# A change to a kernel

A Trainium2 kernel in raw Bass. Each change is traced through the code before it is run; then its result is given, and at the end why.

## The inputs

From the reference program:

~~~python
D_MODEL = 1024
BATCH = 1
SEQ = 256
DEPTH = 2
A_QK_DIM = 64
A_V_DIM = 2 * A_QK_DIM
A_WIDTH = D_MODEL // 2
A_HEADS = A_WIDTH // A_V_DIM
Q_BLOCK = 128
ROPE_THETA = 10000.0
POOL_WINDOWS = (2, 4, 8, 16)
B_WIDTH = D_MODEL // 2
POOL_GROUP = B_WIDTH // len(POOL_WINDOWS)
AB_IN = 3 * A_WIDTH + B_WIDTH
C_DIM = 128
C_HEADS = D_MODEL // C_DIM
C_IN = 4 * D_MODEL
CHUNK = 64
D_FF = ((8 * D_MODEL // 3 + 255) // 256) * 256
ALPHA = (2 * DEPTH) ** 0.25
BETA = (8 * DEPTH) ** -0.25
LN_EPS = 1e-5
N_AB = (DEPTH + 1) // 2
N_C = DEPTH // 2
kernel_name = "diffattn_pool_hgrn2_macaron_deepnorm"
_drawn_inputs = setup_inputs
def setup_inputs(seed: int = 0) -> dict:
    key = jax.random.key(seed)
    ks = jax.random.split(key, 20)
    def n(k, shape, s):
        return jax.random.normal(k, shape, jnp.float32) * s
    x = n(ks[0], (BATCH, SEQ, D_MODEL), 1.0)
    offsets = jax.random.randint(ks[1], (BATCH, 1), 0, 4096, dtype=jnp.int32)
    positions = offsets + jnp.arange(SEQ, dtype=jnp.int32)[None, :]
    return {
        "x": x,
        "positions": positions,
        "ln_gain": 1.0 + n(ks[2], (DEPTH, 3, D_MODEL), 0.05),
        "ln_bias": n(ks[3], (DEPTH, 3, D_MODEL), 0.02),
        "ffn1_w_in": n(ks[4], (DEPTH, D_MODEL, 2 * D_FF), D_MODEL ** -0.5),
        "ffn1_w_out": n(ks[5], (DEPTH, D_FF, D_MODEL), BETA * D_FF ** -0.5),
        "ffn2_w_in": n(ks[6], (DEPTH, D_MODEL, 2 * D_FF), D_MODEL ** -0.5),
        "ffn2_w_out": n(ks[7], (DEPTH, D_FF, D_MODEL), BETA * D_FF ** -0.5),
        "ab_w_in": n(ks[8], (N_AB, D_MODEL, AB_IN), D_MODEL ** -0.5),
        "ab_w_o": n(ks[9], (N_AB, A_WIDTH + B_WIDTH, D_MODEL), BETA * (A_WIDTH + B_WIDTH) ** -0.5),
        "diff_lambda": n(ks[10], (N_AB, 4, A_QK_DIM), 0.1),
        "diff_subln": 1.0 + n(ks[11], (N_AB, A_V_DIM), 0.05),
        "pool_w": n(ks[12], (N_AB, len(POOL_WINDOWS), POOL_GROUP, POOL_GROUP), POOL_GROUP ** -0.5),
        "pool_scale": 1.0 + n(ks[13], (N_AB, B_WIDTH), 0.1),
        "c_w_in": n(ks[14], (N_C, D_MODEL, C_IN), D_MODEL ** -0.5),
        "c_w_o": n(ks[15], (N_C, D_MODEL, D_MODEL), BETA * D_MODEL ** -0.5),
        "c_norm": 1.0 + n(ks[16], (N_C, C_DIM), 0.05),
        "hgrn_gamma": n(ks[17], (DEPTH, D_MODEL), 0.1),
    }
def setup_inputs(seed=0):
    import zlib
    import numpy as np
    out = dict(_drawn_inputs(seed))
    spreads = {}
    factors = {'diff_subln': 5.021, 'pool_scale': 2.676, 'c_norm': 5.266, 'hgrn_gamma': 8.0}
    for name, (base, spread) in spreads.items():
        noise = np.random.default_rng([zlib.crc32(name.encode()), seed]).standard_normal(out[name].shape)
        drawn = base * np.exp(spread * noise) if base else spread * noise
        out[name] = __import__('jax').numpy.asarray(drawn.astype(out[name].dtype))
    for name, factor in factors.items():
        out[name] = (out[name] * factor).astype(out[name].dtype)
    return out
~~~

## The kernel

This version passes the check below. Parts that the changes do not touch are left out, as marked.

~~~python
from contextlib import ExitStack
import concourse.bass as bass
from concourse import mybir
ALU = mybir.AluOpType
ACT = mybir.ActivationFunctionType
AX = mybir.AxisListType
F32 = mybir.dt.float32
F32R = mybir.dt.float32r
I32 = mybir.dt.int32
U8 = mybir.dt.uint8
P = 128
D = 1024
SEQ = 256
TT = SEQ // P
KB = D // P
# ... lines 16 to 23 left out
RAW = 3
RING = 6
# ... lines 26 to 43 left out
ORDER = ("F0", "AB", "F1", "F2", "C", "F3")
def build(nc, x, positions, ln_gain, ln_bias, ffn1_w_in, ffn1_w_out, ffn2_w_in, ffn2_w_out, ab_w_in, ab_w_o,
          diff_lambda, diff_subln, pool_w, pool_scale, c_w_in, c_w_o, c_norm, hgrn_gamma, consts, out):
    with ExitStack() as ctx:
        def sb(name, shape, dt=F32):
            return ctx.enter_context(nc.sbuf_tensor(name, shape, dt))
        def sem(name):
            return ctx.enter_context(nc.semaphore(name))
# ... lines 52 to 54 left out
        x_tok = sb("x_tok", [P, TT, D])
        xT_hi = sb("xT_hi", [P, KB, SEQ], F32R)
        xT_lo = sb("xT_lo", [P, KB, SEQ], F32R)
# ... lines 58 to 82 left out
        pair = [psum[:, 2 * i:2 * i + 2] for i in (0, 2, 1, 3)]
        Y = [bank[0:2], bank[2:4]]
        G = bank[4:6]
        T = bank[6:8]
        raw_landed = [sem(f"raw_landed{i}") for i in range(RAW)]
        hi_ready, lo_ready, unit_used = sem("hi_ready"), sem("lo_ready"), sem("unit_used")
        x_landed, const_landed, gb_landed = sem("x_landed"), sem("const_landed"), sem("gb_landed")
        chunk_done = [sem(f"chunk_done{t}") for t in range(TT)]
        silu_ready, hid_ready, hidT_done, hidT_hi, hidT_lo = (
            sem("silu_ready"), sem("hid_ready"), sem("hidT_done"), sem("hidT_hi_ready"), sem("hidT_lo_ready"))
        y_done, var_ready, rstd_ready, x_ready = sem("y_done"), sem("var_ready"), sem("rstd_ready"), sem("x_ready")
        gb_used = sem("gb_used")
        xT_done, xT_hi_ready, xT_lo_ready = sem("xT_done"), sem("xT_hi_ready"), sem("xT_lo_ready")
        dve_step, act_step, pool_step = sem("dve_step"), sem("act_step"), sem("pool_step")
        out_stored = sem("out_stored")
        S = {n: sem(n) for n in (
# ... lines 99 to 102 left out
            "c_tables_landed", "gamma_landed", "gamma_used", "lb_arg", "lb_exp", "lb_ready", "sig_ready", "f_ready",
            "logf_ready", "logf_hi", "logf_lo", "q_ready", "val_ready", "gate_ready", "c_tab_ready",
            "c_kqT_done", "c_kqT_ready", "gate_sig", "expo_done", "expo_ready", "fac_ready", "lvl_done", "sc_ready",
            "klT_done", "klT_ready", "st_done", "st_ready", "co_done", "co_copied", "c_ssq", "c_rms", "c_on",
            "c_oT_done", "c_oT_hi", "c_oT_lo", "c_half_done")}
# ... lines 108 to 114 left out
        for name, n in (("F0", FFN_UNITS), ("AB", 2 * len(AB_CHUNKS) + 4), ("F1", FFN_UNITS), ("F2", FFN_UNITS),
# ... lines 116 to 120 left out
        AHEAD = 3
        FFN = {"F0": (0, ffn1_w_in, ffn1_w_out), "F1": (0, ffn2_w_in, ffn2_w_out),
               "F2": (1, ffn1_w_in, ffn1_w_out), "F3": (1, ffn2_w_in, ffn2_w_out)}
        NORMS = {"F0": (0, 0.5 / ALPHA), "AB": (1, 1.0 / ALPHA), "F1": (2, 0.5 / ALPHA),
                 "F2": (3, 0.5 / ALPHA), "C": (4, 1.0 / ALPHA), "F3": (5, 0.5 / ALPHA)}
        SILUS = {"F0": 0, "F1": 1, "F2": 2, "F3": 3}
        BEFORE_C = "F2" if "C" in ORDER else None
# ... lines 128 to 197 left out
        gam = region(1536, 2, D)
        lb_tmp = region(7168, D)
# ... lines 200 to 203 left out
        def _(sp):
# ... lines 205 to 259 left out
            for t in range(TT):
                for h in range(2):
                    sp.wait_ge(x_ready, 4 * len(ORDER) - 3 + 2 * t + h)
                    sp.dma_start(out[0, t * P:(t + 1) * P, h * 512:(h + 1) * 512],
                                 x_tok[:, t, h * 512:(h + 1) * 512]).then_inc(out_stored, 16)
            sp.wait_ge(out_stored, 16 * 4)
        @block.scalar
        def _(act):
            steps = [0]
            def step(ins):
                steps[0] += 1
                ins.then_inc(act_step, 1)
                act.wait_ge(act_step, steps[0])
            def split_hi(n, i=None):
                slot, use = n % RAW, n // RAW
                if n >= N_UNITS:
                    return
                if i is None:
                    act.wait_ge(raw_landed[slot], 32 * (use + 1))
# ... lines 279 to 281 left out
                else:
                    used, value, per_iteration = used_by[n - RING]
                    act.wait_ge(raw_landed[slot], i * (32 * RING // RAW) + 32 * (use + 1))
                    act.wait_ge(used, i * per_iteration + value)
                nc.scalar.copy(w_hi[:, n % RING], raw[:, slot]).then_inc(hi_ready, 1)
# ... lines 287 to 297 left out
            def ffn(name, m):
# ... lines 299 to 302 left out
                ffn_silu(name, 0, 0, G[0])
                xT_split(m, 1)
                act.wait_ge(hid_ready, hid + 1)
                ffn_silu(name, 0, 1, G[1])
                split_hi(s0 + 4)
                ffn_silu(name, 1, 0, G[0])
# ... lines 309 to 311 left out
                ffn_silu(name, 1, 1, G[1])
# ... lines 313 to 315 left out
                if name == BEFORE_AB:
                    act.wait_ge(S["ang_ready"], 1)
                    nc.scalar.activation(sincos, ang[:, 4:6].rearrange("p a (t f) -> p a t f", t=TT), ACT.Sin
# ... lines 319 to 327 stand in the diff
                        for t in range(TT):
                            split_hi(n + t, i)
# ... lines 330 to 335 stand in the diff
                    ffn_silu(name, t, c, G[t])
                    if t == 0:
                        split_hi(n + 1)
# ... lines 339 to 343 left out
            def mix_ab(m):
# ... lines 345 to 347 left out
                split_hi(s0 + AHEAD)
                xT_split(m, 1)
                for n in range(1, 4):
                    split_hi(s0 + AHEAD + n)
                split_hi(s0 + AHEAD + 4)
                act.wait_ge(chunk_done[0], k + 3)
                nc.scalar.copy(v_tok[:, 0], G[0]).then_inc(S["v_ready"], 1)
# ... lines 355 to 359 left out
                split_hi(s0 + AHEAD + 5)
                act.wait_ge(chunk_done[1], k + 3)
                nc.scalar.copy(v_tok[:, 1], G[1]).then_inc(S["v_ready"], 1)
                exps(0)
                exps(1)
                split_hi(s0 + AHEAD + 6)
# ... lines 366 to 368 left out
                split_hi(s0 + AHEAD + 7)
# ... lines 370 to 393 left out
            def exps(it):
# ... lines 395 to 398 left out
                for c in range(2):
                    for h in range(2):
                        ins = nc.scalar.activation(probs[t][:, c, h], score[t][:, c, h], ACT.Exp,
# ... lines 402 to 404 left out
            def u_copy(t):
                act.wait_ge(chunk_done[t], CHUNKS_BEFORE["AB"] + 4)
                nc.scalar.copy(u_tok[:, t], G[t]).then_inc(S["u_ready"], 1)
# ... lines 408 to 420 left out
            def mix_c(m):
# ... lines 422 to 424 left out
                for g in range(GROUPS):
                    par = g % 2
                    for slot, (j, t) in enumerate(SLOTS[g]):
                        split_hi(s0 + AHEAD + 4 * g + slot)
                        if g == 0 and slot == 0:
                            xT_split(m, 1)
                        if g == 0 and slot == 3:
                            log_decay(g)
                        act.wait_ge(chunk_done[t], k + 2 * g + j + 1)
                        src = G[j] if g == 0 else G[t]
# ... lines 435 to 440 left out
                        else:
                            if g == 0:
                                act.wait_ge(S["lb_ready"], 1)
                            if g >= 2:
                                act.wait_ge(S["c_on"], 4 * (g - 1))
# ... lines 446 to 457 stand in the diff
                                head_kqT(hd + 1)
                            head_exp(hd)
                            if hd:
                                head_squares(hd - 1)
                        else:
# ... lines 463 to 473 stand in the diff
                head_squares(6)
                head_state(7)
                head_squares(7)
                oT_split(3)
                split_hi(s0 + AHEAD + 19)
            def log_decay(g):
                par = g % 2
                act.wait_ge(S["f_ready"], 2 * g + 2)
                step(nc.scalar.activation(logf, logf, ACT.Ln))
                if g >= 2:
                    act.wait_ge(S["expo_done"], 4 * (g - 1))
                nc.scalar.copy(hT_hi[:, par].rearrange("p (t f) -> p t f", t=TT), logf).then_inc(S["logf_hi"], 1)
            def head_kqT(hd):
                act.wait_ge(S["c_kqT_done"], hd + 1)
                if hd >= 2:
                    act.wait_ge(S["lvl_done"], 2 * hd - 2)
                nc.scalar.copy(kqT[:, hd % 2].rearrange("p a f -> p (a f)"), bank[0]).then_inc(S["c_kqT_ready"], 1)
            def head_exp(hd):
                act.wait_ge(S["expo_done"], 2 * hd + 2)
                if hd:
                    act.wait_ge(S["co_done"], hd)
                for b in range(2):
                    nc.scalar.activation(fac[:, 4 * b:4 * b + 4].rearrange("p l t f -> p t l f"),
                                         levels_both[:, :, b].rearrange("p t (l f) -> p t l f", l=4), ACT.Exp
                                         ).then_inc(S["expo_ready"], 1)
            def head_state(hd):
# ... lines 500 to 502 left out
                nc.scalar.copy(state, bank[0][:, 0:P]).then_inc(S["st_ready"], 1)
            def head_squares(hd):
                act.wait_ge(S["co_done"], hd + 1)
                for t in range(TT):
                    col = 2 * (hd % 2) + t
                    nc.scalar.activation(bank[1][:, (2 + t) * P:(3 + t) * P], bank[1][:, t * P:(t + 1) * P],
                                         ACT.Square, accum_out=ssq[:, 0, col:col + 1]).then_inc(S["c_ssq"], 1)
            def oT_split(p):
                act.wait_ge(S["c_oT_done"], p + 1)
                nc.scalar.activation(xT_hi[:, 2 * p:2 * p + 2].rearrange("p h f -> p (h f)"), bank[0], ACT.Copy,
                                     scale=cols[:, 1:2]).then_inc(S["c_oT_hi"], 1)
            act.dma_start(ident[:], consts[:, C_ID:C_ID + P]).then_inc(const_landed, 16)
            for t in range(TT):
                act.dma_start(x_tok[:, t], x[0, t * P:(t + 1) * P]).then_inc(x_landed, 16)
            split_hi(0)
            split_hi(1)
            xT_split(0, 0)
            split_hi(2)
            for m, name in enumerate(ORDER):
                if name == "AB":
                    mix_ab(m)
                elif name == "C":
# ... lines 525 to 528 left out
        def _(dve):
            steps = [0]
            def step(ins):
                steps[0] += 1
                ins.then_inc(dve_step, 1)
                dve.wait_ge(dve_step, steps[0])
            def split_lo(n, i=None):
                if n >= N_UNITS:
                    return
                dve.wait_ge(hi_ready, n + 1 if i is None else i * RING + (n + 1))
                nc.vector.tensor_tensor(w_lo[:, n % RING], raw[:, n % RAW], w_hi[:, n % RING].bitcast(F32),
                                        ALU.subtract).then_inc(lo_ready, 1)
            def xT_split(m, t):
                for h in range(2):
                    dve.wait_ge(xT_hi_ready, 4 * m + 2 * t + h + 1)
                    dst = (slice(None), slice(4 * h, 4 * h + 4), slice(t * P, (t + 1) * P))
                    nc.vector.tensor_tensor(xT_lo[dst], T[h].rearrange("p (k f) -> p k f", k=4),
                                            xT_hi[dst].bitcast(F32), ALU.subtract).then_inc(xT_lo_ready, 1)
            def norm_stats(name, t):
# ... lines 548 to 550 left out
                for h in range(2):
                    xs = x_tok[:, t, h * 512:(h + 1) * 512]
                    step(nc.vector.scalar_tensor_tensor(out=xs, in0=y[t][h], scalar=factor, in1=xs,
                                                        op0=ALU.mult, op1=ALU.add))
                    step(nc.vector.bn_stats(stats[:, t, h], xs))
                nc.vector.bn_aggr(mv[:, t], stats[:, t].rearrange("p a b -> p (a b)")).then_inc(var_ready, 1)
            def norm_gain(name, t):
                n = NORMS[name][0]
                dve.wait_ge(var_ready, 2 * n + t + 1)
                dve.wait_ge(gb_landed, 32 * (n + 1))
                for h in range(2):
                    xs = x_tok[:, t, h * 512:(h + 1) * 512]
                    ins = nc.vector.scalar_tensor_tensor(out=xs, in0=xs, scalar=mv[:, t, 0:1],
                                                         in1=ln_gb[:, 0, h * 512:(h + 1) * 512],
                                                         op0=ALU.subtract, op1=ALU.mult)
                step(ins)
            def norm_scale(name, t):
                n = NORMS[name][0]
                dve.wait_ge(rstd_ready, 2 * n + t + 1)
                for h in range(2):
                    xs = x_tok[:, t, h * 512:(h + 1) * 512]
                    nc.vector.scalar_tensor_tensor(out=xs, in0=xs, scalar=rstd[:, t:t + 1],
                                                   in1=ln_gb[:, 1, h * 512:(h + 1) * 512],
                                                   op0=ALU.mult, op1=ALU.add).then_inc(x_ready, 1)
# ... lines 575 to 578 left out
            def ffn_hidden(name, t, g, nth, hid):
                dve.wait_ge(silu_ready, nth + (2 * SILUS[name] * NC + 1))
                nc.vector.tensor_tensor(hid, g[:, FC:2 * FC], ffn_tok[:, 0, t], ALU.mult).then_inc(hid_ready, 1)
# ... lines 582 to 585 left out
            def ffn(name, m):
# ... lines 587 to 590 left out
                else:
                    split_lo(s0 + 3)
                ffn_hidden(name, 0, G[0], 0, ffn_tok[:, 1, 0])
                if m:
                    split_lo(s0 + 3)
# ... lines 596 to 615 stand in the diff
                        for t in range(TT):
                            split_lo(n + t, i)
                            ffn_hidden(name, t, G[t], c * 2 + t, ffn_tok[:, 1, t])
                        split_lo(n + 2, i)
                        ffn_hidT(name, c, par)
# ... lines 621 to 626 stand in the diff
                        norm_stats(name, 0)
                    ffn_hidden(name, t, G[t], c * 2 + t, ffn_tok[:, 1, t])
                    if t:
                        norm_gain(name, 0)
                    else:
                        split_lo(n + 1)
# ... lines 633 to 635 left out
                    if t == 0:
                        split_lo(n + 2)
                        split_lo(n + 3)
                norm_scale(name, 0)
            def rope_tables():
                dve.wait_ge(S["ab_tables_landed"], 16 * 5)
                step(nc.vector.tensor_copy(pos_f[:], pos_i[:]))
                a3 = ang[:, 0].rearrange("p (t f) -> p t f", t=TT)
                for t in range(TT):
                    step(nc.vector.tensor_scalar(a3[:, t], invf, pos_f[:, t:t + 1], None, ALU.mult))
                step(nc.vector.tensor_scalar(ang[:, 1], ang[:, 0], 0.15915494309189535, ROUND, ALU.mult, ALU.add))
                step(nc.vector.tensor_scalar(ang[:, 2], ang[:, 1], ROUND, None, ALU.subtract))
                src = ang[:, 0]
                for part in (TWO_PI_1, TWO_PI_2, TWO_PI_3):
                    step(nc.vector.scalar_tensor_tensor(out=ang[:, 3], in0=ang[:, 2], scalar=-part, in1=src,
                                                        op0=ALU.mult, op1=ALU.add))
                    src = ang[:, 3]
                step(nc.vector.tensor_scalar(ang[:, 4], ang[:, 3], 3.1415925, -3.1415925, ALU.min, ALU.max))
                step(nc.vector.tensor_scalar(ang[:, 1], ang[:, 4], -1.0, None, ALU.mult))
                step(nc.vector.tensor_tensor(ang[:, 1], ang[:, 1], ang[:, 4], ALU.max))
                nc.vector.tensor_scalar(ang[:, 5], ang[:, 1], -1.0, 1.5707963267948966, ALU.mult, ALU.add
                                        ).then_inc(S["ang_ready"], 1)
                for a in range(2):
                    ins = nc.vector.tensor_tensor_reduce(out=ang[:, 2], in0=lamv[:, 2 * a], in1=lamv[:, 2 * a + 1],
                                                         scale=1.0, scalar=0.0, op0=ALU.mult, op1=ALU.add,
                                                         accum_out=lam[:, a:a + 1])
                    if a == 0:
                        step(ins)
                    else:
                        ins.then_inc(S["lam_prod"], 1)
            def head_constants():
                dve.wait_ge(S["lam_exp"], 1)
                step(nc.vector.tensor_tensor(lam[:, 4:5], lam[:, 3:4], lam[:, 2:3], ALU.subtract))
                step(nc.vector.tensor_scalar(lam[:, 5:6], lam[:, 4:5], LAMBDA_INIT, None, ALU.subtract))
                step(nc.vector.tensor_scalar(cols[:, 0:1], cols[:, 0:1], (1.0 - LAMBDA_INIT) * P ** 0.5, None, ALU.mult))
            def rope(i, t):
# ... lines 672 to 676 left out
                cs = sincos[:, 1, t].unsqueeze(1).to_broadcast([P, 8, 32])
# ... lines 678 to 685 left out
                nc.vector.tensor_tensor(o[:, :, 1], o[:, :, 1], tmp[:, :, 1], ALU.add).then_inc(S["rope_done"], 1)
            def mix_ab(m):
# ... lines 688 to 712 left out
                for g in range(4):
                    dve.wait_ge(S["poolT_hi"], 2 * (g // 2) + 2)
                    nc.vector.scalar_tensor_tensor(
                        out=xT_lo[:, 4 + g], in0=bank[4 + g // 2][:, (g % 2) * SEQ:(g % 2 + 1) * SEQ],
                        scalar=cols[:, 2 + g:3 + g], in1=xT_hi[:, 4 + g].bitcast(F32),
                        op0=ALU.mult, op1=ALU.subtract).then_inc(S["poolT_lo"], 1)
                split_lo(s0 + AHEAD + 8)
                for t in range(TT):
                    dve.wait_ge(S["o_rms"], t + 1)
                    nc.vector.tensor_tensor(o_tok[:, t].rearrange("p (h f) -> p h f", h=4),
                                            T[t].rearrange("p (h f) -> p h f", h=4),
                                            ssq[:, 1, 4 * t:4 * t + 4].unsqueeze(2).to_broadcast([P, 4, P]),
                                            ALU.mult).then_inc(S["o_ready"], 1)
                for t in range(TT):
                    dve.wait_ge(S["oT_hi"], t + 1)
                    nc.vector.scalar_tensor_tensor(
                        out=xT_lo[:, 0:4, t * P:(t + 1) * P], in0=bank[2 + t].rearrange("p (h f) -> p h f", h=4),
                        scalar=cols[:, 0:1], in1=xT_hi[:, 0:4, t * P:(t + 1) * P].bitcast(F32),
                        op0=ALU.mult, op1=ALU.subtract).then_inc(S["oT_lo"], 1)
                split_lo(s0 + AHEAD + 9)
                split_lo(s0 + AHEAD + 10)
                norm("AB", 0)
                split_lo(s0 + AHEAD + 11)
            def maxima(it):
# ... lines 737 to 739 left out
                for c in range(2):
                    ins = nc.vector.tensor_tensor(diag[:, c], diag[:, c],
                                                  causal[:].unsqueeze(1).to_broadcast([P, 2, P]), ALU.add)
                step(ins)
                nc.vector.tensor_reduce(sm_max[:, t], score[t], AX.X, ALU.max, negate=True
                                        ).then_inc(S["prob_bias"], 1)
            def weights(it):
                hp, t = it // 2, it % 2
                hs = slice(2 * hp, 2 * hp + 2)
                dve.wait_ge(S["prob_ready"], it + 1)
                step(nc.vector.reciprocal(sm_fac[:, t, 0:2], sm_sum[:, t, 1, hs]))
                step(nc.vector.scalar_tensor_tensor(out=sm_fac[:, t, 2:4], in0=sm_fac[:, t, 0:2], scalar=lam[:, 5:6],
                                                    in1=sm_sum[:, t, 0, hs], op0=ALU.mult, op1=ALU.mult))
                if it >= 2:
                    dve.wait_ge(S["wT_done"], it - 1)
                for h in range(2):
                    ins = nc.vector.scalar_tensor_tensor(out=wts[t][:, h], in0=probs[t][:, 1, h],
                                                         scalar=sm_fac[:, t, 2 + h:3 + h], in1=probs[t][:, 0, h],
                                                         op0=ALU.mult, op1=ALU.add)
                ins.then_inc(S["w_ready"], 1)
                if hp == 1:
                    nc.vector.scalar_tensor_tensor(out=eps_sum[:, t], in0=sm_sum[:, t, 0], scalar=LN_EPS * P,
                                                   in1=sm_sum[:, t, 0], op0=ALU.mult, op1=ALU.mult
                                                   ).then_inc(S["eps_ready"], 1)
            def layer_c_tables():
                dve.wait_ge(S["c_tables_landed"], 16)
                nc.vector.tensor_copy(decay[:], stage[:, 0:N_DECAY])
                nc.vector.tensor_copy(level_mask[:], stage[:, N_DECAY:]).then_inc(S["c_tab_ready"], 1)
                dve.wait_ge(S["c_tab_ready"], 1)
                step(nc.vector.memset(scT, 0.0))
            def lower_bound_args():
                g0, g1 = gam[:, 0], gam[:, 1]
                dve.wait_ge(S["gamma_landed"], 32)
# ... lines 773 to 785 stand in the diff
                norm(ORDER[m - 1], 1)
                for g in range(GROUPS):
                    par = g % 2
                    for slot, (j, t) in enumerate(SLOTS[g]):
                        split_lo(s0 + AHEAD + 4 * g + slot)
                        src = G[j] if g == 0 else G[t]
                        if g == 0 and slot == 0:
                            xT_split(m, 1)
                            nc.vector.tensor_copy(ln_gb[:], gam).then_inc(S["lb_ready"], 1)
                            dve.wait_ge(S["lb_ready"], 1)
                        if slot == 3:
# ... lines 797 to 800 left out
                        if j == 0:
                            gs = slice(g * 256, (g + 1) * 256)
                            rest, lb, f = ln_gb[:, 0, gs], ln_gb[:, 1, gs], logf[:, t]
                            dve.wait_ge(S["sig_ready"], 2 * g + t + 1)
                            nc.vector.tensor_tensor(q_tok[:, t], q_tok[:, t], src[:, 0:256], ALU.mult
                                                    ).then_inc(S["q_ready"], 1)
                            step(nc.vector.tensor_tensor(f, f, rest, ALU.mult))
                            step(nc.vector.tensor_tensor(k_tok[:, t], rest, f, ALU.subtract))
                            nc.vector.scalar_tensor_tensor(out=f, in0=f, scalar=1e-18, in1=lb,
                                                           op0=ALU.max, op1=ALU.add).then_inc(S["f_ready"], 1)
                        else:
                            dve.wait_ge(S["gate_sig"], 2 * g + t + 1)
                            nc.vector.tensor_tensor(gate[:, par, t], gate[:, par, t], src[:, 256:512], ALU.mult
                                                    ).then_inc(S["gate_ready"], 1)
# ... lines 815 to 835 stand in the diff
                norm("C", 0)
                split_lo(s0 + AHEAD + 19)
            def head_factors(hd):
                dve.wait_ge(S["c_kqT_ready"], hd + 1)
                dve.wait_ge(S["expo_ready"], 2 * hd + 1)
                a = kqT[:, hd % 2]
                ins = nc.vector.tensor_tensor(fac[:, 0], fac[:, 0],
                                              bass.AP(a.tensor, a.offset, [a.ap[0], (3 * P, 2), (1, P)]), ALU.mult)
                for l, half in enumerate(LEVELS):
                    if l == 3:
                        dve.wait_ge(S["expo_ready"], 2 * hd + 2)
                    v = fac[:, 1 + l].rearrange("p t f -> p (t f)").rearrange("p (n s j) -> p n s j", s=2, j=half)
                    o = bass.AP(a.tensor, a.offset, [a.ap[0], (2 * half, SEQ // (2 * half)), (2 * P + half, 2),
                                                     (1, half)])
                    ins = nc.vector.tensor_tensor(v, v, o, ALU.mult)
                ins.then_inc(S["fac_ready"], 1)
# ... lines 852 to 872 left out
            def head_out(hd):
                g = hd // 2
                dve.wait_ge(S["c_rms"], hd + 1)
                dve.wait_ge(S["gate_ready"], 2 * g + 2)
                for t in range(TT):
                    col = 2 * (hd % 2) + t
                    nc.vector.scalar_tensor_tensor(
                        out=o_half[hd // 4][:, t, (hd % 4) * P:(hd % 4 + 1) * P], in0=bank[1][:, t * P:(t + 1) * P],
                        scalar=ssq[:, 1, col:col + 1], in1=gate[:, g % 2, t, (hd % 2) * P:(hd % 2 + 1) * P],
                        op0=ALU.mult, op1=ALU.mult).then_inc(S["c_on"], 1)
            def oT_split(p):
                dve.wait_ge(S["c_oT_hi"], p + 1)
                dst = xT_lo[:, 2 * p:2 * p + 2].rearrange("p h f -> p (h f)")
                src = xT_hi[:, 2 * p:2 * p + 2].rearrange("p h f -> p (h f)")
                nc.vector.scalar_tensor_tensor(out=dst, in0=bank[0], scalar=cols[:, 1:2], in1=src.bitcast(F32),
                                               op0=ALU.mult, op1=ALU.subtract).then_inc(S["c_oT_lo"], 1)
            split_lo(0)
            split_lo(1)
            xT_split(0, 0)
            split_lo(2)
            for m, name in enumerate(ORDER):
                if name == "AB":
                    mix_ab(m)
                elif name == "C":
# ... lines 897 to 901 left out
        def _(pool):
            steps = [0]
            def step(ins):
                steps[0] += 1
                ins.then_inc(pool_step, 1)
                pool.wait_ge(pool_step, steps[0])
            step(nc.gpsimd.memset(mhalf[:], -0.5))
            def load_gb(n):
                l, j = divmod(n, 3)
                for a, src in enumerate((ln_gain, ln_bias)):
                    pool.dma_start(ln_gb[:, a], src[l, j:j + 1].to_broadcast([P, D])).then_inc(gb_landed, 16)
            def norm(n):
                for t in range(TT):
                    pool.wait_ge(var_ready, 2 * n + t + 1)
                    step(nc.gpsimd.tensor_scalar(veps[:, t:t + 1], mv[:, t, 1:2], 1.0, LN_EPS / ALPHA ** 2,
# ... lines 917 to 922 stand in the diff
                               ).then_inc(S["ab_tables_landed"], 16)
                pool.dma_start(invf, consts[:, C_INVF:C_INVF + 32]).then_inc(S["ab_tables_landed"], 16)
                pool.dma_start(lamv.rearrange("p a b -> p (a b)"),
# ... lines 926 to 935 left out
            for n, name in enumerate(ORDER):
                if name == "AB":
                    for t in range(TT):
                        pool.wait_ge(S["eps_ready"], t + 1)
                        pool.wait_ge(S["o_ssq"], t + 1)
                        step(nc.gpsimd.tensor_tensor(ssq[:, 0, 4 * t:4 * t + 4], ssq[:, 0, 4 * t:4 * t + 4],
                                                     eps_sum[:, t], ALU.add))
# ... lines 943 to 945 left out
                if name == "C":
                    for hd in range(8):
                        pool.wait_ge(S["c_ssq"], 2 * hd + 2)
                        cs = slice(2 * (hd % 2), 2 * (hd % 2) + 2)
                        step(nc.gpsimd.tensor_scalar(ssq[:, 0, cs], ssq[:, 0, cs], 1.0 / P, LN_EPS,
                                                     ALU.mult, ALU.add))
                        nc.gpsimd.tensor_tensor(ssq[:, 1, cs], ssq[:, 0, cs], mhalf[:, 0:2], ALU.pow
# ... lines 953 to 958 left out
                if name == "AB":
                    pool.dma_start(stage.rearrange("p a b -> p (a b)"), consts[:, C_DECAY:C_END]
                                   ).then_inc(S["c_tables_landed"], 16)
                    for l in range(2):
                        pool.dma_start(gam[:, l], hgrn_gamma[l:l + 1].to_broadcast([P, D])
                                       ).then_inc(S["gamma_landed"], 16)
        @block.tensor
        def _(pe):
            def xT(m, t):
                for h in range(2):
# ... lines 969 to 975 stand in the diff
                        ins = nc.tensor.transpose(T[h][:, k * P:(k + 1) * P],
                                                  x_tok[:, t, (4 * h + k) * P:(4 * h + k + 1) * P], ident[:])
# ... lines 978 to 982 left out
            FIRST, SECOND = range(4), range(4, KB)
            def project(n, i, t, g, blocks=range(KB)):
                for kh in range(2):
                    kks = [kk for kk in blocks if kk // 4 == kh]
                    if not kks:
                        continue
                    pe.wait_ge(lo_ready, n + kh + 1 if i is None else i * RING + (n + kh + 1))
                    slot = (n + kh) % RING
                    for kk in kks:
                        k, ts = kk % 4, slice(t * P, (t + 1) * P)
                        ins = three_passes(g, xT_hi[:, kk, ts], xT_lo[:, kk, ts],
                                           w_hi[:, slot, k * 512:(k + 1) * 512], w_lo[:, slot, k * 512:(k + 1) * 512],
                                           kk == 0, kk == KB - 1)
                    if kk == KB - 1:
                        ins.then_inc(chunk_done[t], 1)
                    elif t == TT - 1 and kk == 3:
                        ins.then_inc(unit_used, 1)
            def first_chunks(m, n):
# ... lines 1001 to 1003 left out
                project(n, None, 0, G[0])
                project(n + 2, None, 0, G[1], FIRST)
                xT(m, 1)
                project(n + 2, None, 0, G[1], SECOND)
                pe.wait_ge(xT_lo_ready, 4 * m + 4)
            def rows(n, i, t, a_hi, a_lo, first, last, free, y=Y, ks=(0, 1)):
                pe.wait_ge(lo_ready, n + 1 if i is None else i * RING + (n + 1))
                slot = n % RING
                for k in ks:
                    for h in range(2):
                        cs = slice(k * D + h * 512, k * D + (h + 1) * 512)
                        ins = three_passes(y[t][h], a_hi(k), a_lo(k), w_hi[:, slot, cs], w_lo[:, slot, cs],
# ... lines 1016 to 1036 left out
            def ffn(name, m):
# ... lines 1038 to 1040 left out
                project(s0, None, 1, G[0])
                pe.wait_ge(hid_ready, hid + 2)
                project(s0 + 2, None, 1, G[1], FIRST)
                hidden_T(name, ((0, ffn_tok[:, 1, 0]), (2, ffn_tok[:, 1, 1])))
                project(s0 + 2, None, 1, G[1], SECOND)
# ... lines 1046 to 1048 left out
                with pe.Fori(0, NPAIR) as i:
                    for par in range(2):
                        n, c = s0 + 5 + 3 * par, i * 2 + (2 + par)
                        for t in range(TT):
                            pe.wait_ge(hid_ready, c * 2 + (hid - 1 + t))
                            project(n, i, t, G[t])
# ... lines 1055 to 1057 left out
                a, c = s0 + FFN_UNITS - 4, NC - 1
                pe.wait_ge(hid_ready, c * 2 + (hid - 1))
                project(a, None, 0, G[0])
# ... lines 1061 to 1069 stand in the diff
                down(name, a + 3, None, c, 0, 1, False, True, (0,))
                if m + 1 < len(ORDER):
                    xT(m + 1, 0)
                down(name, a + 3, None, c, 0, 1, False, True, (1,))
            def mix_ab(m):
                s0 = phases["AB"]
                u0 = s0 + 2 * len(AB_CHUNKS)
                def scores(it):
# ... lines 1078 to 1080 left out
                    for h in range(2):
                        for c in range(2):
                            rs = slice(64 * c, 64 * c + 64)
# ... lines 1084 to 1095 left out
                def outputs(it):
                    hp, t = it // 2, it % 2
                    pe.wait_ge(S["wT_ready"], it + 1)
                    for h in range(2):
                        hs = slice((2 * hp + h) * P, (2 * hp + h + 1) * P)
# ... lines 1101 to 1105 left out
                def out_rows(t, i):
                    j = OUT_UNITS["AB"][i]
                    ts = slice(t * P, (t + 1) * P)
# ... lines 1109 to 1173 left out
            def mix_c(m):
                s0 = phases["C"]
                first_chunks(m, s0)
                for g in range(GROUPS):
                    for slot, (j, t) in enumerate(SLOTS[g]):
                        if g == 0:
# ... lines 1180 to 1186 left out
                            project(s0 + 2 * j, None, 1, G[j])
                        else:
# ... lines 1189 to 1191 left out
                            elif j == 0:
                                pe.wait_ge(S["gate_ready"], 2 * (g - 1) + t + 1)
                            else:
                                pe.wait_ge(S["q_ready"], 2 * g + t + 1)
                                pe.wait_ge(S["sig_ready"], 2 * g + t + 1)
                            project(s0 + 2 * (2 * g + j), None, t, G[t])
# ... lines 1198 to 1204 stand in the diff
                                head_kqT(0)
                            if hd % 2 == 0:
                                head_kqT(hd + 1)
                            head_exponents(hd)
                        else:
                            if hd % 2:
# ... lines 1211 to 1219 stand in the diff
                out_rows(u0, 0, 2)
                head_outputs(6)
                head_exponents(7)
                head_levels(7)
                head_outputs(7)
                out_rows(u0, 1, 0)
                out_rows(u0, 1, 1, (0,))
                head_oT(3)
# ... lines 1228 to 1234 left out
            def out_rows(u0, t, j, ks=(0, 1)):
                pe.wait_ge(S["c_oT_lo"], j + 1)
                if t == 0 and j == 0:
                    pe.wait_ge(S["gate_ready"], 2 * GROUPS)
                ts = slice(t * P, (t + 1) * P)
                return rows(u0 + j, None, t, lambda k: xT_hi[:, 2 * j + k, ts], lambda k: xT_lo[:, 2 * j + k, ts],
                            j == 0, j == 3, t == TT - 1, Y_MIX["C"], ks)
            def head_kqT(hd):
# ... lines 1243 to 1249 stand in the diff
                for a, src in enumerate((k_tok, q_tok)):
                    for t in range(TT):
                        ins = nc.tensor.transpose(bank[0][:, (2 * a + t) * P:(2 * a + t + 1) * P], src[:, t, hs],
                                                  ident[:])
                ins.then_inc(S["c_kqT_done"], 1)
            def head_exponents(hd):
                g, hs = hd // 2, slice((hd % 2) * P, (hd % 2 + 1) * P)
                pe.wait_ge(S["logf_lo"], g + 1)
                if hd:
                    pe.wait_ge(S["sc_ready"], 2 * hd)
                hi, lo = (h[:, g % 2].rearrange("p (t f) -> p t f", t=TT) for h in (hT_hi, hT_lo))
                for t in range(TT):
                    for b, d0, d1 in (((0, 0, 4), (1, 4, 8)) if t == 0 else ((0, 8, 9), (0, 1, 4), (1, 4, 8))):
                        c0 = P if (d0, d1) == (1, 4) else 0
                        dst = LV[t][:, b, c0:c0 + (d1 - d0) * P]
                        rhs = decay[:, d0:d1].rearrange("p l f -> p (l f)")
                        nc.tensor.matmul(dst, hi[:, t, hs], rhs, start=True, stop=False)
                        ins = nc.tensor.matmul(dst, lo[:, t, hs], rhs, start=False, stop=True)
                    ins.then_inc(S["expo_done"], 1)
            def head_levels(hd):
                g, hs = hd // 2, slice((hd % 2) * P, (hd % 2 + 1) * P)
                pe.wait_ge(S["fac_ready"], hd + 1)
                for t in range(TT):
# ... lines 1273 to 1278 left out
                    if t == 0:
                        last_read, count = {6: (S["c_oT_lo"], 3), 7: (S["st_ready"], 7)}.get(
                            hd, (S["c_kqT_ready"], hd + 2))
                        pe.wait_ge(last_read, count)
# ... lines 1283 to 1287 left out
            def head_outputs(hd):
                g, hs = hd // 2, slice((hd % 2) * P, (hd % 2 + 1) * P)
                pe.wait_ge(S["st_ready"], hd + 1)
                pe.wait_ge(S["sc_ready"], 2 * hd + 2)
                if hd:
                    pe.wait_ge(S["c_on"], 2 * hd)
                nc.tensor.matmul(bank[1][:, 0:P], scT[:, 0], val[:, g % 2, 0, hs], start=True, stop=True)
                nc.tensor.matmul(bank[1][:, P:2 * P], scT[:, 1], val[:, g % 2, 1, hs], start=True, stop=False)
                nc.tensor.matmul(bank[1][:, P:2 * P], fac[:, 0, 1], state, start=False, stop=True
# ... lines 1297 to 1303 stand in the diff
                    hh = 2 * p + h
                    for t in range(TT):
                        ins = nc.tensor.transpose(bank[0][:, (2 * h + t) * P:(2 * h + t + 1) * P],
                                                  o_half[hh // 4][:, t, (hh % 4) * P:(hh % 4 + 1) * P], ident[:])
                ins.then_inc(S["c_oT_done"], 1)
            pe.wait_ge(const_landed, 16)
            for m, name in enumerate(ORDER):
                if name == "AB":
                    mix_ab(m)
                elif name == "C":
# ... lines 1314 to 1361 left out
~~~

## The check

Each version is built for the chip and then run in the instruction-level simulator with its race detector on. The run must end, and the outputs must be finite and agree with the reference within bounds. A version can fail by a data race, a semaphore race, a deadlock, NaN or inf, wrong values, a read of memory that it has not written, or a refusal by the build. The simulator fills memory that was never written with NaN and refuses most reads of bytes that still belong to an earlier tile. The race detector takes semaphore waits and drains, with what follows from them, as order. Queue order serves between TensorE's matmuls and transposes, except in the row-tile case below; on another engine it does not order a compute instruction's write after an earlier compute instruction's read, whatever the distance. It also counts as data races, when nothing orders them, two engines on one PSUM bank and 32-partition quadrant, reads included; two matmuls from different row tiles of one tiling mode into one bank and quadrant; and two Pool instructions in which different Q7 cores both read or both write the same 16 partitions, the cores being counted from each operand's start partition. A wait on an engine's compute instruction covers its earlier compute instructions. Most reads of SBUF or PSUM bytes last written under another tensor's name are refused, padding included.

## Change 1, to the kernel above

~~~diff
--- before.py
+++ after.py
@@ -319,9 +319,6 @@
                                          ).then_inc(S["sincos_ready"], 1)
                     act.wait_ge(S["lam_prod"], 1)
                     nc.scalar.activation(lam[:, 2:4], lam[:, 0:2], ACT.Exp).then_inc(S["lam_exp"], 1)
-                if name == BEFORE_C:
-                    act.wait_ge(S["lb_arg"], 1)
-                    nc.scalar.activation(gam, gam, ACT.Exp).then_inc(S["lb_exp"], 1)
                 with act.Fori(0, NPAIR) as i:
                     for par in range(2):
                         n, c = s0 + 8 + 3 * par, i * 2 + (2 + par)
@@ -330,6 +327,9 @@
                             ffn_silu(name, t, c, G[t])
                         split_hi(n + 2, i)
                         ffn_hidT(name, c, par)
+                if name == "F1" and BEFORE_C:
+                    act.wait_ge(S["lb_arg"], 1)
+                    nc.scalar.activation(gam, gam, ACT.Exp).then_inc(S["lb_exp"], 1)
                 n, c = s0 + FFN_UNITS - 1, NC - 1
                 split_hi(n)
                 for t in range(TT):
@@ -446,12 +446,16 @@
                             nc.scalar.copy(val[:, par, t], src[:, 0:256]).then_inc(S["val_ready"], 1)
                             nc.scalar.activation(gate[:, par, t], src[:, 256:512], ACT.Sigmoid
                                                  ).then_inc(S["gate_sig"], 1)
-                        if g and slot == 2:
-                            log_decay(g)
                         hd = (4 * g + slot - 3) // 2
                         if hd < 0:
                             continue
-                        if slot % 2:
+                        if hd == 6:
+                            oT_split(0)
+                            head_squares(5)
+                            oT_split(1)
+                            head_exp(6)
+                            head_kqT(7)
+                        elif slot % 2:
                             if hd == 0:
                                 head_kqT(0)
                             if hd % 2 == 0:
@@ -463,11 +467,11 @@
                             if hd % 2:
                                 head_kqT(hd + 1)
                             head_state(hd)
-                oT_split(0)
+                            if slot == 2:
+                                log_decay(g)
                 split_hi(s0 + AHEAD + 16)
-                oT_split(1)
+                oT_split(2)
                 split_hi(s0 + AHEAD + 17)
-                oT_split(2)
                 head_state(6)
                 split_hi(s0 + AHEAD + 18)
                 head_exp(7)
@@ -596,20 +600,21 @@
                 xT_split(m, 1)
                 ffn_hidden(name, 0, G[1], 1, ffn_tok[:, 0, 0])
                 split_lo(s0 + 4)
+                if name == BEFORE_C:
+                    lower_bound(0)
                 ffn_hidden(name, 1, G[0], 2, ffn_tok[:, 1, 1])
                 split_lo(s0 + 5)
                 ffn_hidT(name, 0, 0)
                 ffn_hidden(name, 1, G[1], 3, ffn_tok[:, 0, 1])
-                if name == BEFORE_C:
-                    layer_c_tables()
-                    lower_bound_args()
                 split_lo(s0 + 6)
                 split_lo(s0 + 7)
                 ffn_hidT(name, 1, 1)
                 if name == BEFORE_AB:
                     rope_tables()
+                if name == "F1" and BEFORE_C:
+                    layer_c_tables()
                 if name == BEFORE_C:
-                    lower_bound()
+                    lower_bound(1)
                 with dve.Fori(0, NPAIR) as i:
                     for par in range(2):
                         n, c = s0 + 8 + 3 * par, i * 2 + (2 + par)
@@ -621,6 +626,11 @@
                 n, c = s0 + FFN_UNITS - 1, NC - 1
                 if name == BEFORE_AB:
                     head_constants()
+                if name == "F1" and BEFORE_C:
+                    lower_bound_args()
+                if name == BEFORE_C:
+                    lower_bound(2)
+                    lower_bound(3)
                 split_lo(n)
                 for t in range(TT):
                     if t:
@@ -773,13 +783,14 @@
                 step(nc.vector.tensor_tensor(lb_tmp, g0, g1, ALU.max))
                 nc.vector.tensor_tensor(g0, g0, lb_tmp, ALU.subtract)
                 nc.vector.tensor_tensor(g1, g1, lb_tmp, ALU.subtract).then_inc(S["lb_arg"], 1)
-            def lower_bound():
-                g0, g1 = gam[:, 0], gam[:, 1]
+            def lower_bound(part):
+                cs = slice(part * 256, (part + 1) * 256)
+                g0, g1, total = gam[:, 0, cs], gam[:, 1, cs], lb_tmp[:, cs]
                 dve.wait_ge(S["lb_exp"], 1)
-                step(nc.vector.tensor_tensor(lb_tmp, g0, g1, ALU.add))
-                step(nc.vector.reciprocal(lb_tmp, lb_tmp))
-                step(nc.vector.tensor_tensor(g0, lb_tmp, g0, ALU.mult))
-                step(nc.vector.tensor_tensor(g1, lb_tmp, g1, ALU.mult))
+                step(nc.vector.tensor_tensor(total, g0, g1, ALU.add))
+                step(nc.vector.reciprocal(total, total))
+                nc.vector.tensor_tensor(g0, total, g0, ALU.mult)
+                step(nc.vector.tensor_tensor(g1, total, g1, ALU.mult))
             def mix_c(m):
                 s0 = phases["C"]
                 xT_split(m, 0)
@@ -815,21 +826,24 @@
                         hd = (4 * g + slot - 3) // 2
                         if hd < 0:
                             continue
-                        if slot % 2:
+                        if hd == 6:
+                            oT_split(0)
+                            head_out(5)
+                            oT_split(1)
+                            head_factors(6)
+                        elif slot % 2:
                             head_factors(hd)
                             if hd:
                                 head_out(hd - 1)
                         else:
                             head_scores(hd)
-                oT_split(0)
                 split_lo(s0 + AHEAD + 16)
-                oT_split(1)
-                split_lo(s0 + AHEAD + 17)
                 oT_split(2)
                 head_scores(6)
-                split_lo(s0 + AHEAD + 18)
+                split_lo(s0 + AHEAD + 17)
                 head_factors(7)
                 head_out(6)
+                split_lo(s0 + AHEAD + 18)
                 head_scores(7)
                 head_out(7)
                 oT_split(3)
@@ -917,6 +931,7 @@
                                                  ALU.mult, ALU.add))
                     nc.gpsimd.tensor_tensor(rstd[:, t:t + 1], veps[:, t:t + 1], mhalf[:, 0:1], ALU.pow
                                             ).then_inc(rstd_ready, 1)
+            pool.wait_ge(x_landed, 16 * TT)
             with nc.allow_non_contiguous_dma(reason="a few columns of parameters"):
                 pool.dma_start(causal[:], consts[:, C_CAUSAL:C_CAUSAL + P]).then_inc(S["ab_tables_landed"], 16)
                 pool.dma_start(pos_i[:], positions[0].rearrange("(t p) -> p t", p=P)
@@ -969,7 +984,7 @@
                     if m:
                         pe.wait_ge(x_ready, 4 * (m - 1) + 2 * t + h + 1)
                     elif h == 0:
-                        pe.wait_ge(x_landed, 32)
+                        pe.wait_ge(x_landed, 16 * (t + 1))
                     if t:
                         pe.wait_ge(xT_lo_ready, 4 * m + h + 1)
                     for k in range(4):
@@ -1061,9 +1076,9 @@
                 down(name, a + 2, None, c - 1, 1, 0, False, False)
                 hidden_T(name, ((c * 2, ffn_tok[:, 1, 0]),), (0,))
                 pe.wait_ge(hid_ready, c * 2 + hid)
-                project(a, None, 1, G[1], range(2))
+                project(a, None, 1, G[1], FIRST)
                 down(name, a + 3, None, c, 0, 0, False, True)
-                project(a, None, 1, G[1], range(2, KB))
+                project(a, None, 1, G[1], SECOND)
                 down(name, a + 2, None, c - 1, 1, 1, False, False, (0,))
                 hidden_T(name, ((c * 2 + 1, ffn_tok[:, 1, 1]),), (1,))
                 down(name, a + 2, None, c - 1, 1, 1, False, False, (1,))
@@ -1198,7 +1213,11 @@
                         hd = (4 * g + slot - 3) // 2
                         if hd < 0:
                             continue
-                        if slot % 2:
+                        if hd == 6:
+                            head_oT(0)
+                            head_outputs(5)
+                            head_exponents(6)
+                        elif slot % 2:
                             if hd:
                                 head_outputs(hd - 1)
                             else:
@@ -1211,9 +1230,9 @@
                                 head_kqT(hd + 1)
                             head_levels(hd)
                 u0 = s0 + 2 * len(C_CHUNKS)
-                head_oT(0)
+                head_oT(1)
                 out_rows(u0, 0, 0)
-                head_oT(1)
+                head_kqT(7)
                 out_rows(u0, 0, 1)
                 head_oT(2)
                 head_levels(6)
@@ -1243,7 +1262,9 @@
                 g, hs = hd // 2, slice((hd % 2) * P, (hd % 2 + 1) * P)
                 pe.wait_ge(S["q_ready"], 2 * g + 2)
                 pe.wait_ge(S["f_ready"], 2 * g + 2)
-                if hd >= 2:
+                if hd == 7:
+                    pe.wait_ge(S["c_oT_lo"], 2)
+                elif hd >= 2:
                     pe.wait_ge(S["st_ready"], hd - 1)
                 elif hd == 1:
                     pe.wait_ge(S["c_kqT_ready"], 1)
@@ -1297,7 +1318,7 @@
                                  ).then_inc(S["co_done"], 1)
             def head_oT(p):
                 pe.wait_ge(S["c_on"], 4 * p + 4)
-                last_read, count = ((S["c_kqT_ready"], 8), (S["c_oT_lo"], 1), (S["c_oT_lo"], 2),
+                last_read, count = ((S["st_ready"], 6), (S["c_oT_lo"], 1), (S["c_kqT_ready"], 8),
                                     (S["st_ready"], 8))[p]
                 pe.wait_ge(last_read, count)
                 for h in range(2):
~~~

### Trace

**Step 1. The hunks in order.**
- ACT `ffn`: the `gam` Exp (wait `lb_arg`, inc `lb_exp`) moves from F2 before the loop to F1 after the loop.
- ACT `mix_c`: `log_decay(g)` moves behind `head_state` at slot 2. A branch `hd == 6` runs `oT_split(0)`, `head_squares(5)`, `oT_split(1)`, `head_exp(6)`, `head_kqT(7)`. The tail is reordered.
- DVE `ffn`: `layer_c_tables` and `lower_bound_args` move to F1; `lower_bound` becomes four 256-column parts in F2.
- DVE `lower_bound(part)`: slices of `gam` and `lb_tmp`; one step dropped.
- DVE `mix_c`: the `hd == 6` branch, and two `split_lo` calls later in the tail.
- Pool: `pool.wait_ge(x_landed, 16 * TT)` ahead of its table DMAs.
- PE `xT`: `x_landed` 32 becomes `16 * (t + 1)`.
- PE `ffn` tail: `range(2)`/`range(2, KB)` become `FIRST`/`SECOND`.
- PE `mix_c`: the `hd == 6` branch, `head_oT(1)` and `head_kqT(7)` moved.
- PE `head_kqT(7)` waits `c_oT_lo` 2; the `head_oT` wait table changes (bank 0).

**Step 2. Lower-bound work.** `lb_arg` (DVE, F1 after the loop) precedes the ACT Exp (F1 after the loop), because the Exp waits for it. Can the two block each other? DVE reaches `lower_bound_args` before `split_lo(n)` and the last `ffn_hidden`, so nothing from ACT's post-loop part is needed first. Pool issues the gamma loads in its AB turn, and `gamma_landed` 32 is the total of both loads.

In F2, parts 0 to 3 cover columns 0–255 up to 768–1023, all before `mix_c` copies `gam` to `ln_gb`. The dropped step lies between two independent products; the wait on the `g1` product also covers the earlier `g0` one. The parts are disjoint. The base of `region` and the lines around 775–780 are left out; whether another owner overlaps `gam` or `lb_tmp` in F1 cannot be read.

**Step 3. FFN tail.** Old calls: blocks 0,1, then 2,3 and 4–7. `unit_used` rises when a run ends with `kk == 3` at t = 1: formerly in the second call, now in `FIRST`. `SECOND` has no `kh = 0` blocks and skips that wait, then ends with kk = 7 and increments `chunk_done[1]`. One increment of each, as before; `start` at kk 0 and stop at kk 7 are kept.

**Step 4. Where does `hd == 6` fall?** g=3 slot 3 gives (12+3-3)//2 = 6; slot 2 gives 5 and slot 1 gives 5. So the branch runs once, at the last slot (four groups of four).

PE: `head_oT(0)` wants `c_on` 4 (heads 0 and 1) and `st_ready` 6. ACT's sixth state copy is `head_state(5)` at slot 2, after its `head_kqT(6)`, so bank 0's printed readers are finished. `head_outputs(5)` wants `st_ready` 6, `sc_ready` 12, `c_on` 10; `head_out(4)` ran at slot 1 and `head_scores(5)` at slot 2. `head_exponents(6)` wants `sc_ready` 12 and `logf_lo` 4.

ACT: `oT_split(0)`, then squares(5) on `co_done` 6, then `oT_split(1)` on `c_oT_done` 2. DVE: split 0 (`c_oT_hi` 1), `head_out(5)` (`c_rms` 6, from Pool after squares(5)), split 1. PE's `head_oT(1)` needs only `c_on` 8 and `c_oT_lo` 1. No cycle appears.

**Step 5. Do early `oT_split` writes hit live `xT_hi`/`xT_lo`?** The last projection stands before `head_oT(0)` on PE, and ACT waits for `c_oT_done` 1, which covers it. DVE writes `xT_lo` behind `c_oT_hi`. That rewrite is ordered.

**Step 6. The bank 0 chain afterwards.** `head_oT(1)` waits `c_oT_lo` 1; `head_kqT(7)` waits 2; `head_oT(2)` waits `c_kqT_ready` 8; `head_levels(6)` waits `c_oT_lo` 3 before its first use; `head_oT(3)` waits `st_ready` 8. Each names the previous reader.

ACT's `head_kqT(7)` needs `lvl_done` 12, which is head 5. `out_rows(u0, 0, 0)` needs the `u0` weights (s0+16) split in the loop, whose last is s0+AHEAD+15 = s0+18. `out_rows(u0, 0, 1)` needs s0+17, also split. The delayed `split_lo` of s0+20 and s0+21 frees `raw` later, but `split_hi(s0+21)` needs only the raw slot of s0+18. `head_factors(7)` needs `head_exp(7)`, which stands behind that split and needs PE's `head_exponents(7)`, reached after `head_outputs(6)`. The chain moves on.

**Step 7. `log_decay` later.** At g=1 slot 2, hd=1, the even branch is taken, so the call still occurs for g = 1, 2, 3; g=0 keeps its own. PE's `head_exponents(2g)` comes at slot 3, so nothing printed at slot 2 needs `logf_hi` of g.

**Step 8. Pool's new wait.** 32 is the total of the two x loads, both issued by ACT without any need of Pool. It always passes, and only with both loads complete.

**Step 9. PE's `x_landed` wait.** The printed producer is:
`for t in range(TT): act.dma_start(x_tok[:, t], ...).then_inc(x_landed, 16)`.
Both loads go out back to back, with no wait between them, onto one semaphore. PE at m=0, t=0, h=0 now runs `pe.wait_ge(x_landed, 16)` and transposes `x_tok[:, 0]`. Which increments can make 16?

The Trainium skill's DMA page states that each load's count comes from up to 16 independent engines, and that when two DMAs in flight share one semaphore, a wait for 16·(k+1) can pass before DMA k has landed, because the next DMA's completions fill the count. Eight parts of load 0 with eight of load 1 would meet it. Does the common ACT queue close that? The same page says completion is not FIFO per issuing engine. Does an earlier wait close it? `pe.wait_ge(const_landed, 16)` concerns `ident`, a load of its own.

So the value 16 can be met by different increments, and the read of `x_tok[:, 0]` is not ordered after its load. The former 32 needed both loads complete. At t=1 the wait is 32 and sound.

**Step 10. Do other waits share this shape?** The printed ones ask for totals: `gamma_landed` 32, `ab_tables_landed` 16*5, `out_stored` 64, `raw_landed` 32 per use. The partial count on `x_landed` is new with this change.

**Step 11. Weighing.** The lower-bound move, FFN split and bank 0 reordering close on printed lines, apart from hidden region overlaps. The fault met first is at the first PE transposes: two unordered 16-count DMAs on `x_landed` and a wait for 16. The ambiguous wait should be reported as a semaphore race; the matching data race on `x_tok[:, 0]` is the second possibility. A pass would require the detector to treat two DMAs of one queue as completing in order, which the stated hardware rule denies.

Verdict before the run: it fails with a semaphore race (chance of passing: 17 in 100).

### Result

The version failed with a semaphore race.

~~~text
SemaphoreRace: PE (I-3134) waits for semaphore $106 x_landed >= 16, which can be met by Activation (I-733) (incremented it to 16) and also by Activation (I-734) (incremented it to 32): on hardware the wait may pass after either.
~~~

## Trying a fix

Step 9 found it: PE's `x_landed >= 16` is the t=0 wait, and I-733 and I-734 are likely ACT's two `x_tok` loads. Each load needs its own semaphore, so the early start on `x_tok[:, 0]` survives; Pool then waits for both.

~~~diff
--- before.py
+++ after.py
@@ -87,5 +87,6 @@
         raw_landed = [sem(f"raw_landed{i}") for i in range(RAW)]
         hi_ready, lo_ready, unit_used = sem("hi_ready"), sem("lo_ready"), sem("unit_used")
-        x_landed, const_landed, gb_landed = sem("x_landed"), sem("const_landed"), sem("gb_landed")
+        x_landed = [sem(f"x_landed{t}") for t in range(TT)]
+        const_landed, gb_landed = sem("const_landed"), sem("gb_landed")
         chunk_done = [sem(f"chunk_done{t}") for t in range(TT)]
         silu_ready, hid_ready, hidT_done, hidT_hi, hidT_lo = (
@@ -518,5 +519,5 @@
             act.dma_start(ident[:], consts[:, C_ID:C_ID + P]).then_inc(const_landed, 16)
             for t in range(TT):
-                act.dma_start(x_tok[:, t], x[0, t * P:(t + 1) * P]).then_inc(x_landed, 16)
+                act.dma_start(x_tok[:, t], x[0, t * P:(t + 1) * P]).then_inc(x_landed[t], 16)
             split_hi(0)
             split_hi(1)
@@ -932,5 +933,6 @@
                     nc.gpsimd.tensor_tensor(rstd[:, t:t + 1], veps[:, t:t + 1], mhalf[:, 0:1], ALU.pow
                                             ).then_inc(rstd_ready, 1)
-            pool.wait_ge(x_landed, 16 * TT)
+            for t in range(TT):
+                pool.wait_ge(x_landed[t], 16)
             with nc.allow_non_contiguous_dma(reason="a few columns of parameters"):
                 pool.dma_start(causal[:], consts[:, C_CAUSAL:C_CAUSAL + P]).then_inc(S["ab_tables_landed"], 16)
@@ -985,5 +987,5 @@
                         pe.wait_ge(x_ready, 4 * (m - 1) + 2 * t + h + 1)
                     elif h == 0:
-                        pe.wait_ge(x_landed, 16 * (t + 1))
+                        pe.wait_ge(x_landed[t], 16)
                     if t:
                         pe.wait_ge(xT_lo_ready, 4 * m + h + 1)
~~~

Each semaphore now has one producer and one total, 16, so no other load can meet PE's wait, and both halves stay ordered before their transposes. One semaphore is added. A left-out use of `x_landed` would break on the list, and the moved lower-bound work may overlap a region whose owner is left out. The bank 0 chain closes on printed lines, so a pass is the likelier outcome. Chance of passing: 82 in 100.

The patched version passed the check.

The pass confirms that one semaphore per half of `x_tok` cures the fault in the simulator; the patched version was not run on a chip. Nothing of the change is given up: PE still starts on the first half alone, and Pool still waits for both. No left-out use of `x_landed` broke the build, which the forecast had feared. The moved lower-bound and bank 0 hunks passed together with the patch, none tested alone. Separate semaphores were not the only cure: ACT could also have waited for the first load before it issued the second.

## Why change 1 failed

The rule comes from the message: a wait that different increments can meet does not say which load it waited for. The Trainium skill's DMA page gives the ground, as step 9 read it. Before the change, `pe.wait_ge(x_landed, 32)` protected the transposes, because 32 needs both loads. By that page a chip would be exposed too: PE could transpose rows of `x_tok` that have not landed. This was not run.

The trace in hindsight. Step 9 decided it: it named both loads, the wait and the unordered completions.

Step 6 overstates: "`split_hi(s0+21)` needs only the raw slot of s0+18". The copy also overwrites `w_hi[:, n % RING]`, and with `RING = 6` that is the slot of s0+15; the wait lines of that branch are left out.

Step 10 says that the printed waits ask for totals, but it passes over `gb_landed`. Its wait for `32 * (n + 1)` is a running count, sound where the loads of the next phase are ordered after that wait or after the loads it counts. The calls of `load_gb` are left out, and the pass of the patched version settles this for the simulator.

Step 2 is wrong that the lines around 775–780 are left out: they stand in the diff, as the end of `lower_bound_args` and the start of `lower_bound`. Step 2 did rest on the unseen `region` base, and step 6's `lvl_done` 12 on increments not printed. The pass of the patched version, with the same moves of the lower bound and of bank 0, settles those doubts for the simulator.

The data race on `x_tok[:, 0]` that step 11 held possible is absent there: each half has its own semaphore.

To carry over. When a wait asks for a partial count on a semaphore that several DMAs share, check whether a DMA that it does not mean can supply part of that count. It can if it is ordered neither after the wait nor after the increments that the wait means. Then give each DMA its own semaphore, order the other DMA after one of those, or wait for the total.
